# A change to a kernel

A Trainium2 kernel in raw Bass. Each change is traced through the code before it is run; then its result is given, and at the end why.

## The inputs

From the reference program:

~~~python
D_MODEL = 1024
BATCH = 1
SEQ = 256
DEPTH = 2
CHUNK = 64
N_MIXERS = 2
N_CONV_LAYERS = (DEPTH + 1) // 2
N_MLA_LAYERS = DEPTH // 2
CONV_WIDTH = 31
MLA_HEADS = 8
MLA_NOPE = 128
MLA_ROPE = 64
MLA_V = 128
MLA_Q_RANK = 384
MLA_KV_RANK = 256
ROPE_THETA = 10000.0
Q_BLOCK = 128
PEER_HEADS = 8
PEER_N_KEYS = 128
PEER_N_EXPERTS = PEER_N_KEYS * PEER_N_KEYS
PEER_D_QUERY = 256
PEER_TOPK = 16
PEER_TOKEN_BLOCK = 128
LN_EPS = 1e-5
RMS_EPS = 1e-6
DEEPNORM_ALPHA = (2 * DEPTH) ** 0.25
DEEPNORM_BETA = (8 * DEPTH) ** -0.25
kernel_name = 'hybrid_conv_mla_peer_deepnorm'
_drawn_inputs = setup_inputs
def setup_inputs(seed: int = 0) -> dict:
    key = jax.random.key(seed)
    ks = jax.random.split(key, 32)
    f32 = jnp.float32
    D, L, Lc, Lm = D_MODEL, DEPTH, N_CONV_LAYERS, N_MLA_LAYERS
    nrm = lambda k, shape, s: jax.random.normal(k, shape, f32) * s
    gain = lambda k, shape: 1.0 + 0.02 * jax.random.normal(k, shape, f32)
    x = jax.random.normal(ks[0], (BATCH, SEQ, D), f32)
    offsets = jax.random.randint(ks[1], (BATCH, 1), 0, 4096, dtype=jnp.int32)
    positions = offsets + jnp.arange(SEQ, dtype=jnp.int32)[None, :]
    return {
        'x': x,
        'positions': positions,
        'conv_w_in': nrm(ks[2], (Lc, D, 2 * D), D ** -0.5),
        'conv_b_in': nrm(ks[3], (Lc, 2 * D), 0.02),
        'conv_w_dw': nrm(ks[4], (Lc, CONV_WIDTH, D), CONV_WIDTH ** -0.5),
        'conv_b_dw': nrm(ks[5], (Lc, D), 0.02),
        'conv_ln_g': gain(ks[6], (Lc, D)),
        'conv_ln_b': nrm(ks[7], (Lc, D), 0.02),
        'conv_w_out': nrm(ks[8], (Lc, D, D), D ** -0.5 * DEEPNORM_BETA),
        'conv_b_out': nrm(ks[9], (Lc, D), 0.02),
        'mla_w_in': nrm(ks[10], (Lm, D, MLA_Q_RANK + MLA_KV_RANK + MLA_ROPE), D ** -0.5),
        'mla_q_norm': gain(ks[11], (Lm, MLA_Q_RANK)),
        'mla_kv_norm': gain(ks[12], (Lm, MLA_KV_RANK)),
        'mla_w_uq': nrm(ks[13], (Lm, MLA_Q_RANK, MLA_HEADS * (MLA_NOPE + MLA_ROPE)), MLA_Q_RANK ** -0.5),
        'mla_w_uk': nrm(ks[14], (Lm, MLA_KV_RANK, MLA_HEADS * MLA_NOPE), MLA_KV_RANK ** -0.5),
        'mla_w_uv': nrm(ks[15], (Lm, MLA_KV_RANK, MLA_HEADS * MLA_V), MLA_KV_RANK ** -0.5 * DEEPNORM_BETA),
        'mla_w_out': nrm(ks[16], (Lm, MLA_HEADS * MLA_V, D), (MLA_HEADS * MLA_V) ** -0.5 * DEEPNORM_BETA),
        'peer_w_q': nrm(ks[17], (L, D, PEER_HEADS * PEER_D_QUERY), D ** -0.5),
        'peer_sub_keys': nrm(ks[18], (L, 2, PEER_N_KEYS, PEER_D_QUERY // 2), (PEER_D_QUERY // 2) ** -0.5),
        'peer_u': nrm(ks[19], (L, PEER_N_EXPERTS, D), D ** -0.5),
        'peer_v': nrm(ks[20], (L, PEER_N_EXPERTS, D), DEEPNORM_BETA),
        'ln1_g': gain(ks[21], (L, D)),
        'ln1_b': nrm(ks[22], (L, D), 0.02),
        'ln2_g': gain(ks[23], (L, D)),
        'ln2_b': nrm(ks[24], (L, D), 0.02),
    }
def setup_inputs(seed=0):
    import zlib
    import numpy as np
    out = dict(_drawn_inputs(seed))
    spreads = {}
    factors = {'mla_q_norm': 8.0, 'mla_kv_norm': 8.0}
    for name, (base, spread) in spreads.items():
        noise = np.random.default_rng([zlib.crc32(name.encode()), seed]).standard_normal(out[name].shape)
        drawn = base * np.exp(spread * noise) if base else spread * noise
        out[name] = __import__('jax').numpy.asarray(drawn.astype(out[name].dtype))
    for name, factor in factors.items():
        out[name] = (out[name] * factor).astype(out[name].dtype)
    return out
~~~

## The kernel

This version passes the check below. Parts that the changes do not touch are left out, as marked.

~~~python
from contextlib import ExitStack
import concourse.bass as bass
from concourse import mybir
F32 = mybir.dt.float32
F32R = mybir.dt.float32r
F16 = mybir.dt.float16
I32 = mybir.dt.int32
U32 = mybir.dt.uint32
ACT = mybir.ActivationFunctionType
ALU = mybir.AluOpType
AX = mybir.AxisListType
P = 128
D = 1024
T = 256
HALVES = T // P
KD = D // P
DEPTH = 2
ALPHA = float((2 * DEPTH) ** 0.25)
LN_EPS = 1e-5
RMS_EPS = 1e-6
# ... lines 21 to 29 left out
NOPE, ROPE = 128, 64
Q_RANK, KV_RANK = 384, 256
KQ, KKV = Q_RANK // P, KV_RANK // P
# ... lines 33 to 35 left out
PH = 8
NKEYS = 128
TOPK = 16
HP = 2 * PH
LOWEST = -3.0e38
RING = 3
# ... lines 42 to 45 left out
TALL, WIDE = 4, 4
CANDS = TALL * TOPK + (TOPK - TALL) * WIDE
BATCH = 8
BATCHES = T // BATCH
PER_BATCH = 2
# ... lines 51 to 58 stand in the diff
    FIRST[_name], BLOCKS[_name] = _g, _n
    _g += _n
PROJECTED = {"conv_in": 0, "wq0": 2 * KD, "u0": 2 * KD + HP, "mla_in": 2 * KD + HP + NKEYS}
PROJECTED["wq1"] = PROJECTED["mla_in"] + BLOCKS["mla_in"]
PROJECTED["u1"] = PROJECTED["wq1"] + HP
PARTS = 2
PART = KD // PARTS
SPLITS_BEFORE = [PARTS + KD + HALVES * PARTS * _n for _n in range(2 * DEPTH - 1)]
C_BIN, C_BDW, C_LNG, C_LNB, C_TAPS = 0, 2 * KD, 3 * KD, 4 * KD, 5 * KD
CONV_COLS = 5 * KD + KD * TAPS
M_FREQ = KQ + KKV
MLA_COLS = KQ + KKV + 1
# ... lines 71 to 75 left out
def program(nc, x_rows, x_cols, positions, conv_par, mla_par, ln_par, keys, w_uq, w_uk, w_uv,
            blocks, out):
    with ExitStack() as ctx:
        def sb(name, shape, dtype=F32):
            return ctx.enter_context(nc.sbuf_tensor(name, shape, dtype))
        def sem(name):
            return ctx.enter_context(nc.semaphore(name))
# ... lines 83 to 92 left out
        ones = sb("ones", [P, P])
# ... lines 94 to 98 left out
        work = ctx.enter_context(nc.psum_tensor("work", [P, 4, 512], F32))
        y = ctx.enter_context(nc.psum_tensor("y", [P, 4, 512], F32))
        def room(slot, width, dtype=None):
            flat = big[:].rearrange("p b t -> p (b t)")[:, slot * T:slot * T + width]
            return flat if dtype is None else flat.bitcast(dtype)
# ... lines 104 to 123 left out
        rest = [room(92, NKEYS), room(95, NKEYS)]
# ... lines 125 to 130 left out
        match = room(96, 16 * T, F16).rearrange("p (s k i) -> p s k i", s=2, i=TOPK)
        picked = room(112, 16 * T, F16).rearrange("p (s k i) -> p s k i", s=2, i=TOPK)
        by8 = room(96, 8 * T, F16).rearrange("p (s k i) -> p s k i", s=2, i=8)
        by4 = room(104, 4 * T, F16).rearrange("p (s k i) -> p s k i", s=2, i=4)
        by2 = room(108, 2 * T, F16).rearrange("p (s k i) -> p s k i", s=2, i=2)
# ... lines 136 to 142 stand in the diff
        spare = room(17, T)
# ... lines 144 to 155 stand in the diff
        probsT = room(69, 2 * 3 * P).rearrange("p (s n) -> p s n", s=2)
        att_st = room(72, 64)
# ... lines 158 to 164 stand in the diff
        block_used = sem("block_used")
        emptied = sem("emptied")
        xT_in_ok = [sem(f"xT_input_in_{part}") for part in range(PARTS)]
        conv_par_in = sem("conv_parameters_in")
        keys_in = sem("keys_in")
# ... lines 170 to 174 left out
        consts = sem("constants_made")
# ... lines 176 to 214 left out
        lat_sq_ok = sem("latent_squares")
        rms_mm = sem("rms_sums")
        rms_var = sem("rms_variance")
        rms_std = sem("rms_std")
# ... lines 219 to 224 left out
        value_ok = [sem(f"values_copied_{half}") for half in range(HALVES)]
        q_turn_ok = sem("queries_turned")
# ... lines 227 to 233 left out
        att_h = sem("attention_out_high")
        att_l = sem("attention_out_low")
# ... lines 236 to 245 left out
        end_of = {name: FIRST[name] + BLOCKS[name] for name in FIRST}
        block = ctx.enter_context(nc.Block())
        @block.sync
        def _(sp):
            def load(name, c):
                slot = c % RING
                src = blocks[name[:-1] if name[-1] in "01" else name]
                if name[-1] in "01":
                    src = src[int(name[-1])]
                sp.dma_start(raw[:, slot, :], src[c - FIRST[name]]).then_inc(landed[slot], 16)
            for part in range(PARTS):
                ks = slice(PART * part, PART * (part + 1))
                sp.dma_start(xT_in[:, ks, :], x_cols[:, ks, :]).then_inc(xT_in_ok[part], 16)
# ... lines 259 to 268 left out
            for h in range(HALVES):
                sp.wait_ge(x_ready[h], 2 * DEPTH * (1, PARTS)[h])
                sp.dma_start(out[h], x[:, h, :]).then_inc(out_ok, 16)
            sp.wait_ge(out_ok, 16 * HALVES)
        def make_low(eng, ops, c):
            slot = c % RING
            eng.wait_ge(high_made, c + 1)
            ops.tensor_tensor(low[:, slot, :], raw[:, slot, :], high[:, slot, :].bitcast(F32),
                              ALU.subtract).then_inc(low_made[slot], 1)
        @block.gpsimd
        def _(pool):
# ... lines 280 to 282 left out
            nc.gpsimd.iota(iota[:], [[1, P]], base=0, channel_multiplier=0,
                           allow_small_or_imprecise_dtypes=True).then_inc(consts, 1)
            nc.gpsimd.memset(ident[:], 0.0).then_inc(pool_fill, 1)
            nc.gpsimd.memset(ones[:], 1.0).then_inc(consts, 1)
            nc.gpsimd.memset(padded[:, :, 0:PAD], 0.0).then_inc(consts, 1)
            pool.wait_ge(pool_fill, 1)
            nc.gpsimd.affine_select(out=ident[:], in_=ident[:], compare_op=ALU.not_equal, fill=1.0,
                                    base=0, pattern=[[-1, P]], channel_multiplier=1).then_inc(consts, 1)
            low_stage(0, FIRST["conv_out"] + RING)
            for w in range(2, TAPS):
# ... lines 293 to 296 left out
                nc.gpsimd.tensor_tensor(total, products[:, w - 2, :] if w < 4 else total, product,
                                        ALU.add).then_inc(pool_step, 1)
            pool.wait_ge(pool_step, TAPS - 2)
            nc.gpsimd.tensor_tensor(conv[:, POOL_CHUNK, :], pool_sums[:, 0, :], pool_sums[:, 1, :],
                                    ALU.add).then_inc(pool_conv, 1)
            for layer in range(DEPTH):
                low_stage(FIRST[f"wq{layer}"], FIRST[f"wq{layer}"] + RING)
                u0 = FIRST[f"u{layer}"]
                low_stage(u0 + RING, u0 + PICK_LOWS[0])
                low_stage(u0 + PICK_LOWS[1], u0 + EARLY + 4)
# ... lines 307 to 313 stand in the diff
                    low_stage(FIRST["mla_out"], end_of["mla_out"])
        @block.tensor
        def _(pe):
            def wait_low(c):
                pe.wait_ge(low_made[c % RING], c // RING + 1)
            def project_block(name, c, splits=None, release=False):
                first = FIRST[name]
                wait_low(c)
                s = bank = c % RING
                if name[0] == "u":
                    bank = bank_of(c - first)
                    if c >= first + BANKS:
                        pe.wait_ge(emptied, c - BANKS + 1 - first + PROJECTED[name])
                elif c >= first + RING:
                    pe.wait_ge(emptied, c - RING + 1 - first + PROJECTED[name])
                for k in range(KD):
                    if splits is not None and k % PART == 0:
                        wait_xT(splits + k // PART)
                    cols = slice(k * P, (k + 1) * P)
                    for n, (w, m) in enumerate(((high, xT_high), (high, xT_low), (low, xT_high))):
                        mm = nc.tensor.matmul(work[:, bank, 0:T], w[:, s, cols], m[:, k, :],
                                              start=(k == 0 and n == 0),
                                              stop=(k == KD - 1 and n == 2))
                    if release and k == RING - 1:
                        mm.then_inc(xT_free, 1)
                mm.then_inc(block_used, 1)
            def project(name, blocks=None, splits=None, skip=0):
                first = FIRST[name]
                lo, hi = first + skip, first + (blocks or BLOCKS[name])
                head = max(lo, min(hi, first + RING))
                for g in range(lo, head):
                    project_block(name, g, splits if g == first else None)
                for g in range(head, hi):
                    project_block(name, g)
            def combine_block(a_slot, s, start, stop, halves=range(HALVES)):
                for h in halves:
                    rows = slice(h * P, (h + 1) * P)
                    for n, (a, v) in enumerate(((xT_high, high), (xT_high, low), (xT_low, high))):
                        for m in range(2):
                            mm = nc.tensor.matmul(y[:, 2 * h + m, :], a[:, a_slot, rows],
                                                  v[:, s, m * 512:(m + 1) * 512],
                                                  start=(start and n == 0), stop=(stop and n == 2))
                if HALVES - 1 in halves:
                    mm.then_inc(block_used, 1)
# ... lines 358 to 367 stand in the diff
                last = end_of[name] - RING
                def wait_block(g):
                    wait_low(g)
                    wait_chunk(g - FIRST[name])
                for g in range(FIRST[name], last):
                    wait_block(g)
                    combine_block(g - FIRST[name], g % RING, g == FIRST[name], False)
# ... lines 375 to 381 stand in the diff
                for h in range(HALVES):
                    for k in range(KD):
                        if h == 0 and k == 0:
                            pe.wait_ge(x_ready[0], n + 1)
                        elif h == 1 and k % PART == 0:
                            pe.wait_ge(x_ready[1], PARTS * n + k // PART + 1)
                        mm = nc.tensor.transpose(work[:, 2 * h + k // 4, (k % 4) * P:(k % 4 + 1) * P],
                                                 x[:, h, k * P:(k + 1) * P], ident[:])
                        if k % PART == PART - 1:
                            mm.then_inc(x_turned, 1)
# ... lines 392 to 395 left out
            pe.wait_ge(consts, 4)
# ... lines 397 to 399 left out
            for c, k in enumerate(PE_CHUNKS):
                pe.wait_ge(glu_ok, k + 1)
                for w in range(TAPS):
                    pe.wait_ge(diag_ok, c * TAPS + w + 1)
                    mm = nc.tensor.matmul(y[:, c, 0:T], diagonals[:, c, w, :], padded[:, k, w:w + T],
                                          start=(w == 0), stop=(w == TAPS - 1))
                mm.then_inc(pe_conv, 1)
            by_vector = [k for chunks in DVE_CHUNKS for k in chunks]
            order = by_vector[:2] + list(PE_CHUNKS) + by_vector[2:] + [POOL_CHUNK]
            for n, k in enumerate(order):
# ... lines 410 to 415 left out
                mm = chunk_sum(0, conv, k, n)
            mm.then_inc(stat_mm, 1)
            for k in range(KD):
                pe.wait_ge(sq_ok, k + 1)
                mm = chunk_sum(T, squares, k, k)
            mm.then_inc(stat_mm, 1)
# ... lines 422 to 433 stand in the diff
                        if j >= 4:
                            pe.wait_ge(small_ok, j - 3)
                        elif j < 3:
                            pe.wait_ge(emptied, PROJECTED["wq1"])
                        if j == 12:
                            pe.wait_ge(lat_ok, 2)
                            pe.wait_ge(w_ukv_in, 16 * 3)
                        w, chunks, k0 = (uq_w[:, j], KQ, 0) if j < 12 else (uk_w[:, j - 12], KKV, KQ)
                        for k in range(chunks):
                            mm = nc.tensor.matmul(work[:, j % 4, 0:T], w[:, k, :], latent_n[:, k0 + k, :],
                                                  start=(k == 0), stop=(k == chunks - 1))
                        mm.then_inc(small_mm, 1)
                    def att_scores(h):
                        if h >= 2:
                            pe.wait_ge(att_m, h - 1)
                        for q in range(HALVES):
                            n = (q + 1) * P
                            cols = slice(q * P, q * P + n)
# ... lines 452 to 462 stand in the diff
                        if h >= 1:
                            pe.wait_ge(att_c, h)
                        for q in range(3):
                            mm = nc.tensor.transpose(work[:, 2, q * P:(q + 1) * P],
                                                     probs[:, h % 2, q * P:(q + 1) * P], ident[:])
                        mm.then_inc(att_t, 1)
                    def att_mix(h):
# ... lines 470 to 473 left out
                        if h >= 1:
                            pe.wait_ge(att_l, h)
                        for q, key, start, stop in ((0, 0, True, True), (1, 0, True, False), (1, 1, False, True)):
                            mm = nc.tensor.matmul(work[:, 3, q * P:(q + 1) * P],
# ... lines 478 to 480 left out
                        mm.then_inc(att_o, 1)
                    pe.wait_ge(small_ok, 12 + HEADS)
                    pe.wait_ge(q_turn_ok, 1)
                    att_scores(0)
                    att_scores(1)
                    for h in range(HALVES):
                        for m in range(2):
                            for k in range(KKV):
                                mm = nc.tensor.matmul(y[:, 2 * h + m, :],
                                                      latent_n[:, KQ + k, h * P:(h + 1) * P],
# ... lines 491 to 512 stand in the diff
                project(f"u{layer}", 1)
                pe.wait_ge(emptied, PROJECTED[f"u{layer}"])
                pe.wait_ge(keys_in, 16 * (layer + 1))
                for h in range(HALVES):
                    for j in range(HP):
                        if j % 4 == 0 and h == 1:
                            pe.wait_ge(score_ok, 8 * layer + j // 4 + 1)
                        mm = nc.tensor.matmul(y[:, j // 4, (j % 4) * P:(j % 4 + 1) * P],
                                              queryT[:, j, h * P:(h + 1) * P], keysT[:, j % 2, :],
                                              start=True, stop=True)
                        if j % 4 == 3:
                            mm.then_inc(score_mm, 1)
                project(f"u{layer}", EARLY, skip=1)
                pe.wait_ge(chosen_ok, layer + 1)
                for q in range(3):
                    for h in range(HALVES):
                        n = 2 * q + h
                        mm = nc.tensor.transpose(y[:, n // 4, (n % 4) * P:(n % 4 + 1) * P],
                                                 chosen[:, q, h * P:(h + 1) * P], ident[:])
                mm.then_inc(chosen_mm, 1)
                def spread(b):
# ... lines 534 to 539 left out
                    for t in range(BATCH):
                        cols = slice(t % 4 * NKEYS, (t % 4 + 1) * NKEYS)
                        for part in range(2):
                            token = slice(t * NKEYS, (t + 1) * NKEYS)
                            mm = nc.tensor.matmul(y[:, 2 * q + t // 4, cols], onehots[:, q, 2, token],
                                                  onehots[:, q, part, token],
                                                  start=(part == 0), stop=(part == 1))
                    mm.then_inc(spread_ok, 1)
# ... lines 548 to 556 left out
                first = FIRST[v]
                def gathered(c):
                    wait_low(c)
                    pe.wait_ge(a_low, c + 1 - first + NKEYS * layer)
# ... lines 561 to 563 left out
                last = end_of[v] - RING
                def wait_both(g):
                    wait_low(g)
                    pe.wait_ge(a_low, g + 1 - FIRST[v] + NKEYS * layer)
                combine_last([g % RING for g in range(last, last + RING)], last, wait_both)
# ... lines 569 to 571 left out
        def _(act):
            A = nc.scalar.activation
            def load_table(function, n):
                A(warm[:, n:n + 1], ones[:, 0:1], function)
            def make_high(c):
                slot = c % RING
                act.wait_ge(landed[slot], 16 * (c // RING + 1))
                if c >= RING:
                    act.wait_ge(block_used, c - RING + 1)
                A(high[:, slot, :], raw[:, slot, :], ACT.Copy).then_inc(high_made, 1)
            def project(name, empty, first=0):
                g0 = FIRST[name]
                for c in range(g0 + first, end_of[name]):
                    act.wait_ge(block_used, c + 1)
                    make_high(c + RING)
                    empty(c - g0, c % RING)
            def ln_rows(n, rows=None):
                for r in rows or range(LN_ROWS[n]):
                    act.dma_start(aux[:, r * D:(r + 1) * D],
                                  ln_par[n, r:r + 1, :].to_broadcast([P, D])).then_inc(ln_in[n], 16)
# ... lines 592 to 599 left out
            def split_xT(n):
                for h in range(HALVES):
                    for part in range(PARTS):
                        act.wait_ge(x_turned, PARTS * (HALVES * n + h) + part + 1)
# ... lines 604 to 607 left out
            for part in range(PARTS):
                if part > 0:
                    make_high(0)
                    act.wait_ge(xT_in_ok[part], 16)
                ks = slice(PART * part, PART * (part + 1))
                A(xT_high[:, ks, :], xT_in[:, ks, :], ACT.Copy).then_inc(xT_hi_ok, 1)
# ... lines 614 to 616 left out
            act.wait_ge(consts, 4)
            def diagonal(n):
                c, w = n // TAPS, n % TAPS
                at = C_TAPS + PE_CHUNKS[c] * TAPS + w
                A(diagonals[:, c, w, :], ident[:], ACT.Identity,
                  scale=conv_p[:, at:at + 1]).then_inc(diag_ok, 1)
            for t in range(2 * KD):
# ... lines 624 to 631 left out
                dst = value_gate if gate else value
                A(dst[:, chunk, :], work[:, t % RING, 0:T], ACT.Sigmoid if gate else ACT.Identity,
                  bias=bias).then_inc(emptied, 1)
# ... lines 635 to 638 left out
            for w in range(TAPS):
# ... lines 640 to 642 left out
                A(products[:, w % PRODUCTS, :], padded[:, POOL_CHUNK, w:w + T], ACT.Identity,
                  bias=bias, scale=tap(POOL_CHUNK, w)).then_inc(product_ok, 1)
# ... lines 645 to 652 left out
            for k in range(KD):
                act.wait_ge(mean_ok, k + 1)
                A(squares[:, k, :], conv[:, k, :], ACT.Square).then_inc(sq_ok, 1)
            load_table(ACT.Sqrt, 0)
            act.wait_ge(cvar_ok, 1)
            A(std_c, var_c, ACT.Sqrt).then_inc(cstd_ok, 1)
            load_table(ACT.Silu, 1)
            for k in range(KD + 1):
                if k < KD:
                    act.wait_ge(norm_ok, k + 1)
                    A(squares[:, k, :], conv[:, k, :], ACT.Silu,
                      bias=conv_p[:, C_LNB + k:C_LNB + k + 1],
                      scale=conv_p[:, C_LNG + k:C_LNG + k + 1]).then_inc(silu_ok, 1)
                if k > 0:
                    act.wait_ge(silu_ok, k)
                    A(xT_high[:, k - 1, :], squares[:, k - 1, :], ACT.Copy).then_inc(xT_hi_ok, 1)
            for c in range(FIRST["conv_out"], end_of["conv_out"] - RING):
                make_high(c + RING)
            for layer in range(DEPTH):
                if layer == 1:
                    split_xT(1)
                    for dst, src in ((pos_i, positions.to_broadcast([P, T])), (mla_p, mla_par)):
                        act.dma_start(dst, src).then_inc(mla_par_in, 16)
                    between = [lambda j=j: act.dma_start(uq_w[:, j:j + 4], w_uq[:, j:j + 4]
                                                         ).then_inc(w_uq_in, 16) for j in (0, 4, 8)]
                    between += [lambda j=j: act.dma_start(uk_w[:, j:j + 4], w_uk[:, j:j + 4]
                                                          ).then_inc(w_ukv_in, 16) for j in (0, 4)]
                    between.append(lambda: act.dma_start(uv_w, w_uv).then_inc(w_ukv_in, 16))
                    def empty(t, bank):
# ... lines 682 to 704 stand in the diff
                        dst = queries[:, j, :] if j < 12 else keys_n[:, j - 12, :]
                        A(dst, work[:, j % 4, 0:T], ACT.Copy).then_inc(small_ok, 1)
                    def exps(h):
                        act.wait_ge(att_m, h + 1)
                        for q in range(HALVES):
                            cols = slice(q * P, q * P + (q + 1) * P)
                            n = 4 * (h % 2) + q
                            mm = A(probs[:, h % 2, cols], probs[:, h % 2, cols], ACT.Exp,
                                   bias=att_st[:, n:n + 1], scale=SCALE,
                                   accum_out=att_st[:, 8 + n:9 + n])
                        mm.then_inc(att_e, 1)
                    def emptyo(h):
                        act.wait_ge(att_o, h + 1)
                        A(xT_high[:, h, :], work[:, 3, 0:T],
                          ACT.Copy).then_inc(att_h, 1)
                    load_table(ACT.Exp, 2)
                    exps(0)
                    act.wait_ge(value_mm, 2)
                    A(values[:, 1, :], y[:, 2:4, :].rearrange("p b n -> p (b n)"),
                      ACT.Copy).then_inc(value_ok[1], 1)
                    for h in range(HEADS):
# ... lines 726 to 733 stand in the diff
                    queryT[:, t, :], work[:, bank, 0:T], ACT.Copy).then_inc(emptied, 1))
                u0 = FIRST[f"u{layer}"]
                act.wait_ge(block_used, u0 + 1)
                make_high(u0 + RING)
                for n in range(HALVES * HP // 4):
                    act.wait_ge(score_mm, 8 * layer + n + 1)
                    A(scores[:, 4 * n:4 * n + 4, :].rearrange("p j n -> p (j n)"), y[:, n % 4, :],
                      ACT.Copy).then_inc(score_ok, 1)
                def gelu(n):
                    bank = work[:, bank_of(n), 0:T]
                    if n < EARLY:
                        A(big[:, n, :], bank, ACT.Gelu).then_inc(emptied, 1)
# ... lines 746 to 749 left out
                    A(bank[:, 0:here], bank[:, 0:here], ACT.Gelu).then_inc(late_ok, 1)
# ... lines 751 to 753 left out
                for n in range(EARLY):
                    if n == EXP_AT:
                        act.wait_ge(expo_in, layer + 1)
                        A(cand_v, cand_v, ACT.Exp).then_inc(expo_ok, 1)
# ... lines 758 to 762 left out
                def place(b):
                    done = EARLY + PER_BATCH * b
                    act.wait_ge(spread_ok, batches_before(layer) + b + 1)
                    A(big[:, done:, b * BATCH:(b + 1) * BATCH], spread_gates(b)[:, done:, :],
                      ACT.Copy, scale=1.0 / GATE_SCALE).then_inc(placed, 1)
# ... lines 768 to 775 left out
                def a_hi(c):
                    A(xT_high[:, c % RING, :], big[:, c - v0, :], ACT.Copy).then_inc(a_high, 1)
# ... lines 778 to 784 left out
                act.wait_ge(emptied, PROJECTED[f"u{layer}"] + NKEYS)
# ... lines 786 to 792 left out
        def _(dve):
            V = nc.vector
            count = [0]
            def step(ins):
                count[0] += 1
                ins.then_inc(v_step, 1)
                dve.wait_ge(v_step, count[0])
# ... lines 800 to 807 left out
            def layer_norm(n, end, bias_in=False):
                dve.wait_ge(ln_in[n], 16 * LN_ROWS[n])
                for h in range(HALVES):
# ... lines 811 to 830 left out
                    for part in range(parts):
                        cols = slice(part * D // parts, (part + 1) * D // parts)
# ... lines 833 to 843 left out
            def select(layer):
# ... lines 845 to 861 left out
                rows = HALVES * PH
                dve.wait_ge(v_step, count[0])
                for a, b, at, high_ in ((0, TALL, 0, TOPK), (TALL, TOPK, TALL * TOPK, WIDE)):
                    shape = [P, rows, b - a, high_]
# ... lines 866 to 875 left out
                shape = [P, rows, TOPK]
# ... lines 877 to 935 left out
            def scale_onehots(layer, b):
                q = b % 2
                for part in range(2):
                    ins = V.tensor_tensor(
# ... lines 940 to 1003 left out
            for part in range(PARTS):
                ks = slice(PART * part, PART * (part + 1))
                dve.wait_ge(xT_hi_ok, part + 1)
                V.tensor_tensor(xT_low[:, ks, :], xT_in[:, ks, :], xT_high[:, ks, :].bitcast(F32),
                                ALU.subtract).then_inc(xT_lo_ok, 1)
            dve.wait_ge(consts, 4)
            V.tensor_copy(iota16[:], iota[:])
            dve.wait_ge(conv_par_in, 16)
            def glu(k):
                dve.wait_ge(emptied, 2 * k + 2)
                V.tensor_tensor(padded[:, k, PAD:PAD + T], value[:, k, :], value_gate[:, k, :],
                                ALU.mult).then_inc(glu_ok, 1)
            for g, chunks in enumerate(DVE_CHUNKS):
# ... lines 1017 to 1019 left out
                for w in range(TAPS):
                    if g == 1 and w in GLU_AT:
                        glu(GLU_AT[w])
                    for k, total in zip(chunks, sums):
# ... lines 1024 to 1028 left out
                        else:
                            ins = V.scalar_tensor_tensor(conv[:, k, :] if w == TAPS - 1 else total,
# ... lines 1031 to 1042 left out
            for k in range(KD):
                V.tensor_tensor(conv[:, k, :], conv[:, k, :], mean_c, ALU.subtract).then_inc(mean_ok, 1)
            dve.wait_ge(stat_mm, 2)
            V.tensor_scalar(var_c, work[:, 3, T:2 * T], 1.0 / D, LN_EPS, ALU.mult,
                            ALU.add).then_inc(cvar_ok, 1)
            dve.wait_ge(cstd_ok, 1)
            step(V.reciprocal(rstd_c, std_c))
            for k in range(KD + 2):
                if k < KD:
                    V.tensor_tensor(conv[:, k, :], conv[:, k, :], rstd_c, ALU.mult).then_inc(norm_ok, 1)
                if k >= 2:
                    dve.wait_ge(xT_hi_ok, PARTS + k - 1)
                    V.tensor_tensor(xT_low[:, k - 2, :], squares[:, k - 2, :],
                                    xT_high[:, k - 2, :].bitcast(F32),
                                    ALU.subtract).then_inc(xT_lo_ok, 1)
            dve.wait_ge(x_in, 16 * HALVES)
            dve.wait_ge(ln_in[0], 16 * LN_ROWS[0])
            for h in range(HALVES):
                last = V.scalar_tensor_tensor(x[:, h, :], x[:, h, :], ALPHA, aux[:, 2 * D:3 * D],
# ... lines 1062 to 1064 left out
            for layer in range(DEPTH):
                if layer == 1:
# ... lines 1067 to 1069 left out
                    step(V.tensor_scalar(angle, angle, mla_p[:, M_FREQ:M_FREQ + 1], None, ALU.mult))
                    big_half = 1.5 * 2.0 ** 23
                    step(V.tensor_scalar(turns, angle, 0.15915494309189535, big_half, ALU.mult, ALU.add))
                    step(V.tensor_scalar(turns, turns, big_half, None, ALU.subtract))
                    step(V.tensor_scalar(turns_hi, turns, 1.0 / 4096, big_half, ALU.mult, ALU.add))
                    step(V.tensor_scalar(turns_hi, turns_hi, big_half, 4096.0, ALU.subtract, ALU.mult))
                    step(V.tensor_tensor(turns_lo, turns, turns_hi, ALU.subtract))
                    for part in TWO_PI_PARTS:
                        for k in (turns_hi, turns_lo):
                            step(V.scalar_tensor_tensor(angle, k, -part, angle, ALU.mult, ALU.add))
                    step(V.tensor_scalar(angle, angle, 3.1415925, -3.1415925, ALU.min, ALU.max))
                    step(V.tensor_scalar(spare, angle, -1.0, None, ALU.mult))
# ... lines 1082 to 1094 stand in the diff
                                                          mla_p[:, k:k + 1], rms[:, part, :],
# ... lines 1096 to 1121 stand in the diff
                            dve.wait_ge(att_t, h - 1)
                        step(V.tensor_tensor(probs[:, h % 2, :], work[:, h % 2, 0:3 * P], mask, ALU.add))
                        n = 4 * (h % 2)
                        V.tensor_reduce(att_st[:, 20:21], probs[:, h % 2, 0:P], AX.X, ALU.max)
                        step(V.tensor_reduce(att_st[:, 21:22], probs[:, h % 2, P:3 * P], AX.X, ALU.max))
                        V.tensor_scalar(att_st[:, n:n + 2], att_st[:, 20:22], -SCALE, None,
                                        ALU.mult).then_inc(att_m, 1)
                    def normalise(h):
                        dve.wait_ge(att_e, h + 1)
                        n = 4 * (h % 2)
                        step(V.reciprocal(att_st[:, 24:26], att_st[:, 8 + n:10 + n]))
                        V.tensor_scalar(probs[:, h % 2, 0:P], probs[:, h % 2, 0:P], att_st[:, 24:25],
                                        None, ALU.mult)
                        V.tensor_scalar(probs[:, h % 2, P:3 * P], probs[:, h % 2, P:3 * P],
                                        att_st[:, 25:26], None, ALU.mult).then_inc(att_p, 1)
                    def copies(h):
# ... lines 1138 to 1140 left out
                        V.tensor_copy(probsT[:, h % 2, :], work[:, 2, 0:3 * P]).then_inc(att_c, 1)
                    def out_low(h):
                        dve.wait_ge(att_h, h + 1)
                        V.tensor_tensor(xT_low[:, h, :], work[:, 3, 0:T],
                                        xT_high[:, h, :].bitcast(F32), ALU.subtract).then_inc(att_l, 1)
# ... lines 1146 to 1164 left out
def _two_pi_parts():
    import math
    parts, rest = [6.28125], 2 * math.pi - 6.28125
    for _ in range(2):
        scale = 2.0 ** (10 - math.floor(math.log2(rest)))
# ... lines 1170 to 1173 left out
def kernel(x, positions, conv_w_in, conv_b_in, conv_w_dw, conv_b_dw, conv_ln_g, conv_ln_b,
# ... lines 1175 to 1187 left out
    def stationary(w):
        n = w.shape[1] // P
        return w.reshape(KD, P, n, P).transpose(2, 1, 0, 3).reshape(n, P, KD * P)
    def per_channel(v):
        return v.reshape(-1, P).T
    xr = arr["x"][0]
    w_in = arr["conv_w_in"][0]
    conv_in = stationary(w_in).reshape(2, KD, P, D).transpose(1, 0, 2, 3).reshape(2 * KD, P, D)
    conv_par = np.concatenate(
        [per_channel(arr["conv_b_in"][0]), per_channel(arr["conv_b_dw"][0]),
         per_channel(arr["conv_ln_g"][0]), per_channel(arr["conv_ln_b"][0]),
         arr["conv_w_dw"][0].reshape(TAPS, KD, P).transpose(2, 1, 0).reshape(P, KD * TAPS)], axis=1)
    w = arr["mla_w_in"][0]
# ... lines 1201 to 1210 stand in the diff
    w_uv = arr["mla_w_uv"][0].reshape(KKV, P, D).transpose(1, 0, 2)
    freq = (1.0 / (np.float32(10000.0) ** (np.arange(0, ROPE, 2, dtype=np.float32)
                                           / np.float32(ROPE)))).astype(np.float32)
    mla_par = np.concatenate([per_channel(arr["mla_q_norm"][0]), per_channel(arr["mla_kv_norm"][0]),
                              np.tile(freq, 4)[:, None]], axis=1)
    ln_par = np.stack([np.stack([arr["ln1_g"][0], arr["ln1_b"][0], arr["conv_b_out"][0]]),
                       np.stack([arr["ln2_g"][0], arr["ln2_b"][0], arr["ln2_b"][0]]),
                       np.stack([arr["ln1_g"][1], arr["ln1_b"][1], arr["ln1_b"][1]]),
                       np.stack([arr["ln2_g"][1], arr["ln2_b"][1], arr["ln2_b"][1]])])
    experts = NKEYS * NKEYS
# ... lines 1221 to 1248 left out
~~~

## The check

Each version is built for the chip and then run in the instruction-level simulator with its race detector on. The run must end, and the outputs must be finite and agree with the reference within bounds. A version can fail by a data race, a semaphore race, a deadlock, NaN or inf, wrong values, a read of memory that it has not written, or a refusal by the build. The simulator fills memory that was never written with NaN and refuses most reads of bytes that still belong to an earlier tile. The race detector takes semaphore waits and drains, with what follows from them, as order. Queue order serves between TensorE's matmuls and transposes, except in the row-tile case below; on another engine it does not order a compute instruction's write after an earlier compute instruction's read, whatever the distance. It also counts as data races, when nothing orders them, two engines on one PSUM bank and 32-partition quadrant, reads included; two matmuls from different row tiles of one tiling mode into one bank and quadrant; and two Pool instructions in which different Q7 cores both read or both write the same 16 partitions, the cores being counted from each operand's start partition. A wait on an engine's compute instruction covers its earlier compute instructions. Most reads of SBUF or PSUM bytes last written under another tensor's name are refused, padding included.

## Change 1, to the kernel above

~~~diff
--- before.py
+++ after.py
@@ -51,8 +51,9 @@
 GATE_SCALE = 2.0 ** 15
 assert EARLY + PER_BATCH * BATCHES <= NKEYS
 DIAGONALS = 2
+OUT_LAG = 2
 STREAM = [("conv_in", 2 * KD), ("conv_out", KD), ("wq0", HP), ("u0", NKEYS), ("v0", NKEYS),
-          ("mla_in", KQ + KKV + 2), ("mla_out", KD), ("wq1", HP), ("u1", NKEYS), ("v1", NKEYS)]
+          ("mla_in", KQ + KKV + 1), ("mla_out", KD), ("wq1", HP), ("u1", NKEYS), ("v1", NKEYS)]
 FIRST, BLOCKS = {}, {}
 _g = 0
 for _name, _n in STREAM:
@@ -136,7 +137,7 @@
         onehots = aux[:].bitcast(F16).rearrange("p (s q n) -> p s q n", s=2, q=3)
         chosen = aux[:, 16 * P:16 * P + 3 * T].rearrange("p (q t) -> p q t", q=3)
         latent = room(0, (KQ + KKV) * T).rearrange("p (k t) -> p k t", t=T)
-        k_rot = room(5, 2 * T).rearrange("p (s t) -> p s t", s=2)
+        k_rot = room(5, T).rearrange("p (s t) -> p s t", s=1)
         lat_sq = room(7, (KQ + KKV) * T).rearrange("p (k t) -> p k t", t=T)
         pos_i = room(12, T, I32)
         angle, turns, turns_hi, turns_lo = (room(13 + n, T) for n in range(4))
@@ -144,12 +145,12 @@
         cosT, sinT = room(18, T), room(19, T)
         rms = room(20, 2 * T).rearrange("p (s t) -> p s t", s=2)
         latent_n = room(22, (KQ + KKV) * T).rearrange("p (k t) -> p k t", t=T)
-        k_turned = room(27, 2 * T).rearrange("p (s t) -> p s t", s=2)
+        k_turned = room(27, T).rearrange("p (s t) -> p s t", s=1)
         mla_p = room(29, MLA_COLS)
         mask = room(30, 3 * P)
         queries = room(32, 12 * T).rearrange("p (j t) -> p j t", t=T)
         q_turned = room(44, 4 * T).rearrange("p (j t) -> p j t", t=T)
-        turn_tmp = room(48, 2 * T).rearrange("p (s t) -> p s t", s=2)
+        turn_tmp = room(7, 4 * T).rearrange("p (j t) -> p j t", t=T)
         keys_n = room(50, HEADS * T).rearrange("p (j t) -> p j t", t=T)
         values = room(58, HALVES * D).rearrange("p (h n) -> p h n", n=D)
         probs = room(66, 2 * 3 * P).rearrange("p (s n) -> p s n", s=2)
@@ -158,7 +159,7 @@
         uq_w = room(74, 12 * KQ * P).rearrange("p (j k c) -> p j k c", k=KQ, c=P)
         uk_w = room(92, HEADS * KKV * P).rearrange("p (j k c) -> p j k c", k=KKV, c=P)
         uv_w = room(100, KKV * D).rearrange("p (k n) -> p k n", n=D)
-        k_masked = room(108, 4 * 2 * T).rearrange("p (q s t) -> p q s t", q=4, s=2)
+        k_masked = room(108, 2 * T).rearrange("p (q t) -> p q t", q=2)
         landed = [sem(f"block_landed_{s}") for s in range(RING)]
         high_made = sem("high_made")
         low_made = [sem(f"low_made_{s}") for s in range(RING)]
@@ -307,7 +308,7 @@
                 if layer == 0:
                     low_stage(FIRST["mla_in"], end_of["mla_in"])
                     nc.gpsimd.memset(mask, 0.0).then_inc(pool_fill, 1)
-                    nc.gpsimd.memset(room(108, 4 * 2 * T), 0.0).then_inc(consts, 1)
+                    nc.gpsimd.memset(k_masked, 0.0).then_inc(consts, 1)
                     pool.wait_ge(pool_fill, 2)
                     nc.gpsimd.memset(mask[0:CHUNK, CHUNK:P], MASKED).then_inc(consts, 1)
                     nc.gpsimd.memset(mask[0:CHUNK, 3 * P - CHUNK:3 * P], MASKED).then_inc(consts, 1)
@@ -358,10 +359,10 @@
                 return mm
             def combine_last(a_slots, g0, wait_block):
                 for h in range(HALVES):
-                    for n in range(RING):
+                    for n in range(len(a_slots)):
                         if h == 0:
                             wait_block(g0 + n)
-                        mm = combine_block(a_slots[n], (g0 + n) % RING, False, n == RING - 1, (h,))
+                        mm = combine_block(a_slots[n], (g0 + n) % RING, False, n == len(a_slots) - 1, (h,))
                     if h == 0:
                         mm.then_inc(y_half, 1)
             def combine_all(name, wait_chunk):
@@ -375,7 +376,7 @@
                 combine_last(range(KD - RING, KD), last, wait_block)
             def column_sums(bank, col, src, chunks):
                 for n, k in enumerate(chunks):
-                    mm = nc.tensor.matmul(work[:, bank, col:col + T], ones[:], src[:, k, :],
+                    mm = nc.tensor.matmul(y[:, bank, col:col + T], ones[:], src[:, k, :],
                                           start=(n == 0), stop=(n == len(chunks) - 1))
                 return mm
             def turn_x(n):
@@ -422,12 +423,13 @@
             combine_all("conv_out", lambda k: wait_xT(PARTS + k + 1))
             for layer in range(DEPTH):
                 if layer == 1:
-                    project("mla_in", BLOCKS["mla_in"] - 1,
-                            splits=SPLITS_BEFORE[1] + (HALVES - 1) * PARTS + 1)
+                    project("mla_in", KQ + 1, splits=SPLITS_BEFORE[1] + (HALVES - 1) * PARTS + 1)
                     pe.wait_ge(lat_sq_ok, 1)
-                    column_sums(3, 0, lat_sq, range(KQ))
+                    column_sums(3, 0, lat_sq, range(KQ)).then_inc(rms_mm, 1)
+                    project("mla_in", skip=KQ + 1)
+                    pe.wait_ge(lat_sq_ok, 2)
+                    pe.wait_ge(rms_var, 1)
                     column_sums(3, T, lat_sq, range(KQ, KQ + KKV)).then_inc(rms_mm, 1)
-                    project("mla_in", skip=BLOCKS["mla_in"] - 1)
                     pe.wait_ge(lat_ok, 1)
                     pe.wait_ge(w_uq_in, 16 * 3)
                     for j in range(12 + HEADS):
@@ -452,11 +454,8 @@
                             rows = slice(q * P, (q + 1) * P)
                             nc.tensor.matmul(work[:, h % 2, cols], queries[:, 4 + h, rows],
                                              keys_n[:, h, 0:n], start=True, stop=False)
-                            for s in range(2):
-                                mm = nc.tensor.matmul(work[:, h % 2, cols],
-                                                      q_turned[:, 2 * (h // 4) + s, rows],
-                                                      k_masked[:, h % 4, s, 0:n],
-                                                      start=False, stop=(s == 1))
+                            mm = nc.tensor.matmul(work[:, h % 2, cols], q_turned[:, h // 2, rows],
+                                                  k_masked[:, h % 2, 0:n], start=False, stop=True)
                         mm.then_inc(att_s, 1)
                     def att_out(h):
                         pe.wait_ge(att_p, h + 1)
@@ -491,22 +490,23 @@
                                                       uv_w[:, k, m * 512:(m + 1) * 512],
                                                       start=(k == 0), stop=(k == KKV - 1))
                         mm.then_inc(value_mm, 1)
-                    first, last = FIRST["mla_out"], end_of["mla_out"] - RING
+                    first, last = FIRST["mla_out"], end_of["mla_out"] - OUT_LAG
                     for h in range(HEADS):
                         att_out(h)
                         if h + 2 < HEADS:
                             att_scores(h + 2)
-                        if 1 <= h and first + h - 1 < last:
-                            pe.wait_ge(att_h, h)
-                            pe.wait_ge(att_l, h)
-                            wait_low(first + h - 1)
-                            combine_block(h - 1, (first + h - 1) % RING, h == 1, False)
+                        if h >= OUT_LAG:
+                            k = h - OUT_LAG
+                            pe.wait_ge(att_h, k + 1)
+                            pe.wait_ge(att_l, k + 1)
+                            wait_low(first + k)
+                            combine_block(k, (first + k) % RING, k == 0, False)
                         att_mix(h)
                     def wait_head(g):
                         pe.wait_ge(att_h, g - first + 1)
                         pe.wait_ge(att_l, g - first + 1)
                         wait_low(g)
-                    combine_last(range(KD - RING, KD), last, wait_head)
+                    combine_last(range(KD - OUT_LAG, KD), last, wait_head)
                 turn_x(2 * layer)
                 project(f"wq{layer}", splits=SPLITS_BEFORE[2 * layer] + (HALVES - 1) * PARTS + 1)
                 pe.wait_ge(emptied, PROJECTED[f"u{layer}"] - RING + 1)
@@ -682,23 +682,28 @@
                         dst = latent[:, t, :] if t < KQ + KKV else k_rot[:, t - KQ - KKV, :]
                         A(dst, work[:, bank, 0:T], ACT.Copy).then_inc(emptied, 1)
                     g0 = FIRST["mla_in"]
+                    def rms_root(part):
+                        act.wait_ge(rms_var, part + 1)
+                        A(rms[:, part, :], rms[:, part, :], ACT.Sqrt).then_inc(rms_std, 1)
+                    load_table(ACT.Sqrt, 0)
                     for t in range(BLOCKS["mla_in"]):
-                        if t == BLOCKS["mla_in"] - 1:
-                            load_table(ACT.Sqrt, 0)
-                            act.wait_ge(rms_var, 1)
-                            A(rms[:], rms[:], ACT.Sqrt).then_inc(rms_std, 1)
+                        if t == KQ + 1:
+                            rms_root(0)
                         act.wait_ge(block_used, g0 + t + 1)
                         empty(t, (g0 + t) % RING)
-                        if t == KQ + KKV - 1:
-                            act.wait_ge(emptied, PROJECTED["mla_in"] + t + 1)
-                            A(lat_sq[:], latent[:], ACT.Square).then_inc(lat_sq_ok, 1)
+                        for last, ks in ((KQ - 1, slice(0, KQ)), (KQ + KKV - 1, slice(KQ, KQ + KKV))):
+                            if t == last:
+                                act.wait_ge(emptied, PROJECTED["mla_in"] + t + 1)
+                                A(lat_sq[:, ks], latent[:, ks], ACT.Square).then_inc(lat_sq_ok, 1)
                         make_high(g0 + t + RING)
                         if t < len(between):
                             between[t]()
+                    rms_root(1)
                     act.dma_start(keysT, keys[1]).then_inc(keys_in, 16)
                     ln_rows(2)
                     act.wait_ge(ang_ok, 1)
-                    A(sinT, angle, ACT.Sin)
+                    A(sinT[0:P // 2], angle[0:P // 2], ACT.Sin)
+                    A(sinT[P // 2:P], angle[P // 2:P], ACT.Sin, scale=-1.0)
                     A(cosT, turns, ACT.Sin).then_inc(trig_ok, 1)
                     for j in range(12 + HEADS):
                         act.wait_ge(small_mm, j + 1)
@@ -726,8 +731,8 @@
                         if h + 1 < HEADS:
                             exps(h + 1)
                         emptyo(h)
-                        if 1 <= h and h - 1 + RING < KD:
-                            make_high(FIRST["mla_out"] + h - 1 + RING)
+                        if OUT_LAG <= h and h - OUT_LAG + RING < KD:
+                            make_high(FIRST["mla_out"] + h - OUT_LAG + RING)
                 std(2 * layer, range(FIRST[f"wq{layer}"], FIRST[f"wq{layer}"] + RING))
                 split_xT(2 * layer)
                 project(f"wq{layer}", lambda t, bank: A(
@@ -1082,13 +1087,11 @@
                     step(V.tensor_tensor(spare, spare, angle, ALU.max))
                     V.tensor_scalar(turns, spare, -1.0, 1.5707963267948966, ALU.mult,
                                     ALU.add).then_inc(ang_ok, 1)
-                    dve.wait_ge(rms_mm, 1)
-                    V.tensor_scalar(rms[:, 0, :], work[:, 3, 0:T], 1.0 / Q_RANK, RMS_EPS,
-                                    ALU.mult, ALU.add)
-                    V.tensor_scalar(rms[:, 1, :], work[:, 3, T:2 * T], 1.0 / KV_RANK, RMS_EPS,
-                                    ALU.mult, ALU.add).then_inc(rms_var, 1)
-                    dve.wait_ge(rms_std, 1)
-                    for part, ks in ((0, range(KQ)), (1, range(KQ, KQ + KKV))):
+                    for part, ks, rank in ((0, range(KQ), Q_RANK), (1, range(KQ, KQ + KKV), KV_RANK)):
+                        dve.wait_ge(rms_mm, part + 1)
+                        V.tensor_scalar(rms[:, part, :], y[:, 3, part * T:(part + 1) * T], 1.0 / rank,
+                                        RMS_EPS, ALU.mult, ALU.add).then_inc(rms_var, 1)
+                        dve.wait_ge(rms_std, part + 1)
                         step(V.reciprocal(rms[:, part, :], rms[:, part, :]))
                         for k in ks:
                             last = V.scalar_tensor_tensor(latent_n[:, k, :], latent[:, k, :],
@@ -1096,26 +1099,23 @@
                                                           ALU.mult, ALU.mult)
                         last.then_inc(lat_ok, 1)
                     def turn(dst, src, n):
-                        for s in range(n):
-                            a, b = src[:, 2 * s, :], src[:, 2 * s + 1, :]
-                            V.tensor_tensor(turn_tmp[:, 0, :], b, sinT, ALU.mult)
-                            V.tensor_tensor(turn_tmp[:, 1, :], a, sinT, ALU.mult)
-                            V.tensor_tensor(dst[:, 2 * s, :], a, cosT, ALU.mult)
-                            step(V.tensor_tensor(dst[:, 2 * s + 1, :], b, cosT, ALU.mult))
-                            V.tensor_tensor(dst[:, 2 * s, :], dst[:, 2 * s, :], turn_tmp[:, 0, :],
-                                            ALU.subtract)
-                            step(V.tensor_tensor(dst[:, 2 * s + 1, :], dst[:, 2 * s + 1, :],
-                                                 turn_tmp[:, 1, :], ALU.add))
+                        half = P // 2
+                        shape = [half, n, T]
+                        tmp = turn_tmp[:, 0:n]
+                        for a, b in ((slice(0, half), slice(half, P)), (slice(half, P), slice(0, half))):
+                            V.tensor_tensor(tmp[a], src[b], sinT[b].unsqueeze(1).to_broadcast(shape),
+                                            ALU.mult)
+                        step(V.tensor_tensor(dst, src, cosT.unsqueeze(1).to_broadcast([P, n, T]), ALU.mult))
+                        return V.tensor_tensor(dst, dst, tmp, ALU.add)
                     dve.wait_ge(trig_ok, 1)
-                    turn(k_turned, k_rot, 1)
+                    step(turn(k_turned, k_rot, 1))
                     dve.wait_ge(consts, 4 + 3)
                     for q in range(4):
                         rows = slice(32 * q, 32 * (q + 1))
-                        last = V.tensor_copy(k_masked[rows, q, :, :], k_turned[rows, :, :])
+                        last = V.tensor_copy(k_masked[rows, q % 2, :], k_turned[rows, 0, :])
                     step(last)
                     dve.wait_ge(small_ok, 4)
-                    turn(q_turned, queries, 2)
-                    V.memset(att_st[:, 16:17], 0.0).then_inc(q_turn_ok, 1)
+                    turn(q_turned, queries[:, 0:4], 4).then_inc(q_turn_ok, 1)
                     def maxima(h):
                         dve.wait_ge(att_s, h + 1)
                         if h >= 2:
@@ -1201,10 +1201,10 @@
     half = ROPE // 2
     r0 = Q_RANK + KV_RANK
     mla_in = stationary(np.concatenate(
-        [w[:, :r0], np.tile(w[:, r0:r0 + half], 4), np.tile(w[:, r0 + half:r0 + ROPE], 4)], axis=1))
+        [w[:, :r0], np.tile(w[:, r0:r0 + half], 2), np.tile(w[:, r0 + half:r0 + ROPE], 2)], axis=1))
     uq = arr["mla_w_uq"][0].reshape(Q_RANK, HEADS, NOPE + ROPE)
-    rot = [uq[:, 4 * g:4 * g + 4, NOPE + half * s:NOPE + half * (s + 1)].reshape(Q_RANK, P)
-           for g in range(2) for s in range(2)]
+    rot = [np.concatenate([uq[:, 2 * g:2 * g + 2, NOPE + half * s:NOPE + half * (s + 1)].reshape(Q_RANK, P // 2)
+                           for s in range(2)], axis=1) for g in range(4)]
     uq = np.stack(rot + [uq[:, h, :NOPE] for h in range(HEADS)])
     w_uq = uq.reshape(12, KQ, P, P).transpose(2, 0, 1, 3)
     w_uk = arr["mla_w_uk"][0].reshape(KKV, P, HEADS, P).transpose(1, 2, 0, 3)
~~~

### Trace

1. The hunks in order.
 - `OUT_LAG = 2`; `mla_in` goes from 7 blocks to 6.
 - `k_rot` and `k_turned` shrink to one slot; `turn_tmp` moves to slots 7-10; `k_masked` becomes 2 slots at 108.
 - The Pool memset targets `k_masked`.
 - `combine_last` uses `len(a_slots)`.
 - `column_sums` writes `y` bank 3 instead of `work` bank 3.
 - PE projects 4 blocks, sums q, projects 2 blocks, sums kv; `rms_mm` reaches 2.
 - Scores use one rope matmul per tile.
 - The output combine lags by two heads.
 - ACT: `rms_root` twice, squares split, Sin in two halves, `make_high` lagged.
 - DVE: per-part rms, a new `turn`, masked copies, and `q_turn_ok` on the last add.
 - Host: rope columns repacked.

2. Stream arithmetic. FIRST of `mla_in` is 16+8+16+128+128 = 296; `mla_out` is now 302, `wq1` 310, `u1` 326, `v1` 454. `PROJECTED["wq1"]` uses `BLOCKS["mla_in"]`, so `emptied` gains 6 in both places. Host: 640+64+64 = 768 columns, 6 blocks. Slot residues shift by one. Can `u1`'s first block hit an unread bank? Its wait `PROJECTED[u]-RING+1` leaves wq blocks 14 and 15 possibly unread, in banks 324%3=0 and 325%3=1. `bank_of` is left out. In the passing version these banks were {2,0} in layer 0 and {1,2} in layer 1, so a `bank_of(0)` safe in both is bank 3, which wq never uses. Bank 3 is also free of {0,1}.

3. First wq1 blocks go to banks 1, 2, 0. Block 310 waits for the first part of half 1 at k=0, so the transposed banks 0-2 have been split; bank 3 is not its target. The residue shift does no harm here.

4. Projection interleaving on PE and ACT. `project("mla_in", KQ+1)` covers blocks 0..3; block 3 waits `emptied` at PROJECTED+1. ACT t=0,1,2 empties blocks 0-2 and makes highs of blocks 3, 4, 5; at t=2 it waits for its own `emptied`, squares slots 0-2 and sets `lat_sq_ok`=1. PE sums q, `rms_mm`=1. ACT t=3 needs block 3, issued before the sum, and makes high 302. At t=4 `rms_root(0)` waits `rms_var` 1.

5. Is there a cycle at t=4? DVE gives `rms_var` 1 after `rms_mm` 1, which depends only on ACT's t=2 work. `project(skip=4)` has lo=300, head=300, hi=302, so blocks 4 and 5 run; their highs exist since t=1 and t=2, and they wait `emptied` +2 and +3. ACT t=4 empties 4, squares slots 3-4, `lat_sq_ok`=2. PE then passes `rms_var` 1 and sums kv, `rms_mm`=2. ACT t=5 needs block 5, then `rms_root(1)` waits `rms_var` 2. No cycle. All six `between` lambdas are issued for t=0..5.

6. `y` bank 3. Earlier contents are read by the previous layer norm before `x_ready[1]`, which leads through `x_turned` to the splits that block 0 awaits in both parts, so the q sum comes after. DVE reads columns 0:T after `rms_mm` 1, and PE writes T:2T only after `pe.wait_ge(rms_var, 1)`, so the bank is never shared at one time. The second `start=True` clears bits of the bank but not data, as the Trainium skill's PSUM page states, and part 0 was already read. The value matmuls overwrite bank 3 after PE's `lat_ok` 2, which follows DVE's second read.

7. Small matmuls: bank j%4, with j=3 in `work` bank 3. The removed DVE reader is gone, and the last user there is the split awaited by block 0. j<12 read latent slots 0-2 after `lat_ok` 1; j=12 waits `lat_ok` 2.

8. `rms` handoffs: DVE writes part p, ACT takes the root after `rms_var` p+1, DVE resumes after `rms_std` p+1. Each part is a separate slot.

9. `turn_tmp` on slots 7-10 overlays `lat_sq`. PE's last read of it ends at `rms_mm` 2, which DVE waited for; the ACT squares precede that. The write is ordered. Both are views of `big`, so no name changes.

10. `turn` operands. First trip: a=0:64, b=64:128; inputs `src[b]` and `sinT[b]` both start at partition 64, output at 0. Both inputs share a quadrant, so the Vector page's hang condition is not met, and that page judges output and input quadrants separately, so differing output partitions are usable. `step` on the cosine product covers both tmp writes before the add. For the keys the add is itself stepped, so the next `turn` overwrites tmp safely; for queries it carries `q_turn_ok`, and PE waits on that. `queries[:, 0:4]` stands after `small_ok` 4.

11. Signs. `sinT` lower half is sin, upper half sin(-angle). tmp[0:64] = x2·(-sin) and tmp[64:128] = x1·sin, giving x1cos-x2sin and x2cos+x1sin. `trig_ok` is on the later ACT instruction, and a wait covers earlier ones.

12. Layout. `rot[g]`: rows 0-31 head 2g first half, 32-63 head 2g+1 first half, 64-127 their second halves. Keys: x1 twice, x2 twice. Copies put rows q into `k_masked[q%2]`, so index 0 holds rows 0-31 and 64-95, index 1 the rest; zeros come from the memset behind `consts` 7. `q_turned[:, h//2]` with `k_masked[:, h%2]` matches head h. `freq` tiled four times gives every 32-row band the same frequencies.

13. Lagged combine. ACT makes highs 302-304 during t=3..5; at h=2..6 it makes blocks 3..7, and h=7 is skipped (8<8 is false). At h=2 `make_high(305)` needs `block_used` 303; PE combined block 0 before `att_mix(2)`, which ACT's `emptyo(2)` awaits. Middle: PE h=5 combines block 3, made at ACT h=2. Last: h=7 combines block 5, made at ACT h=4. Then `combine_last(range(6, 8), 308)` uses slots 6 and 7 and highs made at h=5 and 6. Their waits (`block_used` 306, 307) are met at PE h=5 and 6. wq1's highs need 308, 309, 310, supplied by block 5 and the tail. Other `combine_last` callers pass three slots, so they are unchanged.

14. Does the first combine still follow the value copies in `y`? It moved one head later, from after `att_mix(0)` to after `att_mix(1)` as well, so every earlier wait on PE still precedes it. `att_mix`'s value waits are among the lines left out.

15. Weighing. No data race, cycle, wrong sign or unwritten read came out of the printed lines. The riskiest new access is the kv sum into `y` bank 3 beside DVE's read of the q sum, closed by `pe.wait_ge(rms_var, 1)`; the next is the cross-half `turn`, closed by its `step`. The forecast is that it passes, with the left-out lines as the remaining doubt.

Verdict before the run: it passes the check (chance of passing: 86 in 100).

### Result

The version passed the check. It also gave the right result on a Trainium2 chip.

## Why change 1 passed

A near version failed with a data race:

~~~text
PsumBankConflict: PSUM bank conflict (core 0): DVE READ(work) and the earlier PE WRITE(work) both use PSUM bank 3, partitions 0-31, and nothing orders them: the earlier instruction is PE instruction #6291 and engine DVE is only synchronized with PE instructions through #6281.
Prior Instruction I-9220 :  PE Matmult out=[dt.float32@work_set+1536:[[2048, 128], [1, 256]]] in=[dt.float32@big_set+5632:[[32768, 128], [1, 256]], dt.float32@big_set+20096:[[32768, 128], [1, 128]]] start_tensor_calc=True stop_tensor_calc=False tile_size=(128, 128) tile_position=(0, 0) 
[cut]
~~~

From that version to this one:

~~~diff
--- before.py
+++ after.py
@@ -151,5 +151,5 @@
         queries = room(32, 12 * T).rearrange("p (j t) -> p j t", t=T)
         q_turned = room(44, 4 * T).rearrange("p (j t) -> p j t", t=T)
-        turn_tmp = room(50, 4 * T).rearrange("p (j t) -> p j t", t=T)
+        turn_tmp = room(7, 4 * T).rearrange("p (j t) -> p j t", t=T)
         keys_n = room(50, HEADS * T).rearrange("p (j t) -> p j t", t=T)
         values = room(58, HALVES * D).rearrange("p (h n) -> p h n", n=D)
@@ -377,5 +377,5 @@
             def column_sums(bank, col, src, chunks):
                 for n, k in enumerate(chunks):
-                    mm = nc.tensor.matmul(work[:, bank, col:col + T], ones[:], src[:, k, :],
+                    mm = nc.tensor.matmul(y[:, bank, col:col + T], ones[:], src[:, k, :],
                                           start=(n == 0), stop=(n == len(chunks) - 1))
                 return mm
@@ -1090,5 +1090,5 @@
                     for part, ks, rank in ((0, range(KQ), Q_RANK), (1, range(KQ, KQ + KKV), KV_RANK)):
                         dve.wait_ge(rms_mm, part + 1)
-                        V.tensor_scalar(rms[:, part, :], work[:, 3, part * T:(part + 1) * T], 1.0 / rank,
+                        V.tensor_scalar(rms[:, part, :], y[:, 3, part * T:(part + 1) * T], 1.0 / rank,
                                         RMS_EPS, ALU.mult, ALU.add).then_inc(rms_var, 1)
                         dve.wait_ge(rms_std, part + 1)
~~~

The weakest place is the overlap that splitting the RMS step creates. DVE now raises the first `lat_ok` after part 0 and reads the kv sum only afterwards, while PE, past `pe.wait_ge(lat_ok, 1)`, issues the small matmuls. At j = 3 these write `work` bank 3, with only `pe.wait_ge(lat_ok, 1)` of the two reads behind them.

What keeps it right is `y[:, bank, col:col + T]` in `column_sums` with the matching `y[:, 3, part * T:(part + 1) * T]`. The next writer of `y` bank 3, the value matmul, follows `pe.wait_ge(lat_ok, 2)`, hence the second read.

The near version kept the sums in `work`. Its message names a write at offset 1536, which is 3 × 512, bank 3. The input at 5632 is room 22, `latent_n`; the weights at 20096 are 18944 + 3 × 384, `uq_w` j = 3. DVE knew PE through #6281; nine matmuls for j = 0 to 2 lead to #6291, which fits #6281 being the last kv-sum matmul. The read is thus the kv one.

The kernel before the change read both sums before any `lat_ok`. The rule, two engines on one bank and quadrant needing order, stands in the message, the check and the Trainium skill's PSUM page; the page makes it a chip error too. The near version on a chip: not run.

The trace in hindsight. Step 7 decided it: j = 3 writes `work` bank 3 and "The removed DVE reader is gone". Step 6 supplies the other half, that the value matmuls reach `y` bank 3 after `lat_ok` 2. Step 15 ranked the kv sum beside the q read first; that pair is closed by `rms_var`, but the pair that failed in the near version was the j = 3 write against the kv read. Step 2's choice of bank 3 for `bank_of(0)` was an inference over left-out lines; step 6's layer norm reads and step 14's value waits also rest on such lines. The pass, with the right result on the chip, settles those doubts for this version.

To carry over. When a two-part reduction is split so that the first part's completion releases the next PE work, check which PSUM bank that work writes before the second part has been read, and which wait covers the second read.
